# A change to a kernel

A Trainium2 kernel in raw Bass. Each change is traced through the code before it is run; then its result is given, and at the end why.

## The inputs

From the reference program:

~~~python
D_MODEL = 1024
BATCH = 1
SEQ = 128
DEPTH = 2
DEC_BATCH = 1
DEC_SEQ = 256
PAST_LEN = 128
GRID_W = 64
N_HEADS = 8
N_KV_HEADS = 2
HEAD_DIM = 64
GQA_GROUP = N_HEADS // N_KV_HEADS
AXIS_ROPE_DIM = HEAD_DIM // 2
ROPE_THETA = 10000.0
Q_BLOCK = 128
ATT_Q = N_HEADS * HEAD_DIM
ATT_KV = N_KV_HEADS * HEAD_DIM
CONV_CH = 512
CONV_K = 31
FOURIER_GROUPS = 4
FOURIER_GROUP_CH = 128
FOURIER_CH = FOURIER_GROUPS * FOURIER_GROUP_CH
SGU_GROUPS = 4
SGU_GROUP_CH = 128
SGU_CH = SGU_GROUPS * SGU_GROUP_CH
CHUNK = 128
FFN_DIM = 2816
N_SUBLAYERS = 3
N_MOD = 3 * N_SUBLAYERS
EVEN_IN = ATT_Q + 2 * ATT_KV + 2 * CONV_CH
EVEN_OUT = ATT_Q + CONV_CH
ODD_IN = FOURIER_CH + 2 * SGU_CH
ODD_OUT = FOURIER_CH + SGU_CH
N_EVEN = (DEPTH + 1) // 2
N_ODD = DEPTH // 2
RMS_EPS = 1e-6
LN_EPS = 1e-5
kernel_name = 'hybrid_diffusion_prefix_trunk_step'
_drawn_inputs = setup_inputs
def setup_inputs(seed: int = 0) -> dict:
    key = jax.random.key(seed)
    ks = jax.random.split(key, 25)
    def nrm(k, shape, s):
        return jax.random.normal(k, shape, jnp.float32) * s
    return {
        'x_prompt': nrm(ks[0], (BATCH, SEQ, D_MODEL), 1.0),
        'x_sample': nrm(ks[1], (DEC_BATCH, DEC_SEQ, D_MODEL), 1.0),
        'cache_k': nrm(ks[2], (DEC_BATCH, N_EVEN, PAST_LEN, N_KV_HEADS, HEAD_DIM), 1.0),
        'cache_v': nrm(ks[3], (DEC_BATCH, N_EVEN, PAST_LEN, N_KV_HEADS, HEAD_DIM), 1.0),
        'c': nrm(ks[4], (DEC_BATCH, D_MODEL), 1.0),
        'c_ctx': nrm(ks[5], (D_MODEL,), 1.0),
        'w_mod': nrm(ks[6], (DEPTH, D_MODEL, N_MOD * D_MODEL), 0.3 * D_MODEL ** -0.5),
        'b_mod': nrm(ks[7], (DEPTH, N_MOD * D_MODEL), 0.01),
        'norm_g': 1.0 + nrm(ks[8], (DEPTH, N_SUBLAYERS, D_MODEL), 0.05),
        'ffn_w_in': nrm(ks[9], (DEPTH, 2, D_MODEL, 2 * FFN_DIM), D_MODEL ** -0.5),
        'ffn_w_out': nrm(ks[10], (DEPTH, 2, FFN_DIM, D_MODEL), FFN_DIM ** -0.5),
        'ev_w_in': nrm(ks[11], (N_EVEN, D_MODEL, EVEN_IN), D_MODEL ** -0.5),
        'ev_w_out': nrm(ks[12], (N_EVEN, EVEN_OUT, D_MODEL), EVEN_OUT ** -0.5),
        'q_norm_g': 1.0 + nrm(ks[13], (N_EVEN, HEAD_DIM), 0.05),
        'k_norm_g': 1.0 + nrm(ks[14], (N_EVEN, HEAD_DIM), 0.05),
        'conv_w': nrm(ks[15], (N_EVEN, CONV_K, CONV_CH), CONV_K ** -0.5),
        'conv_b': nrm(ks[16], (N_EVEN, CONV_CH), 0.01),
        'conv_norm_g': 1.0 + nrm(ks[17], (N_EVEN, CONV_CH), 0.05),
        'conv_norm_b': nrm(ks[18], (N_EVEN, CONV_CH), 0.01),
        'od_w_in': nrm(ks[19], (N_ODD, D_MODEL, ODD_IN), D_MODEL ** -0.5),
        'od_w_out': nrm(ks[20], (N_ODD, ODD_OUT, D_MODEL), ODD_OUT ** -0.5),
        'sgu_norm_g': 1.0 + nrm(ks[21], (N_ODD, SGU_CH), 0.05),
        'sgu_norm_b': nrm(ks[22], (N_ODD, SGU_CH), 0.01),
        'sgu_w': nrm(ks[23], (N_ODD, SGU_GROUPS, CHUNK, CHUNK), CHUNK ** -0.5),
        'sgu_b': 1.0 + nrm(ks[24], (N_ODD, SGU_GROUPS, CHUNK), 0.01),
    }
def setup_inputs(seed=0):
    import zlib
    import numpy as np
    out = dict(_drawn_inputs(seed))
    spreads = {}
    factors = {'cache_k': 8.0,
     'cache_v': 8.0,
     'b_mod': 3.836,
     'q_norm_g': 8.0,
     'conv_b': 8.0,
     'conv_norm_g': 8.0,
     'conv_norm_b': 8.0,
     'sgu_norm_g': 8.0,
     'sgu_norm_b': 8.0,
     'sgu_b': 8.0}
    for name, (base, spread) in spreads.items():
        noise = np.random.default_rng([zlib.crc32(name.encode()), seed]).standard_normal(out[name].shape)
        drawn = base * np.exp(spread * noise) if base else spread * noise
        out[name] = __import__('jax').numpy.asarray(drawn.astype(out[name].dtype))
    for name, factor in factors.items():
        out[name] = (out[name] * factor).astype(out[name].dtype)
    return out
~~~

## The kernel

This version passes the check below. Parts that the changes do not touch are left out, as marked.

~~~python
from contextlib import ExitStack
import numpy as np
import concourse.bass as bass
import concourse.mybir as mybir
FP32 = mybir.dt.float32
F32R = mybir.dt.float32r
ALU = mybir.AluOpType
ACT = mybir.ActivationFunctionType
AX = mybir.AxisListType
P = 128
D_MODEL, CTX, LAT, PAST = 1024, 128, 256, 128
TOK = CTX + LAT
TT = TOK // P
SEGS = [(0, 0, CTX), (1, CTX, TOK)]
# ... lines 15 to 17 left out
HEADS, KV_HEADS, HD = 8, 2, 64
QT = HEADS * HD // P
GRID_W, THETA = 64, 10000.0
CONV_CH, CONV_K = 512, 31
CT = CONV_CH // P
# ... lines 23 to 37 left out
RING = 4
MRING = 5
TRING = 6
STEP_TILES = [1, 2, 1, 2]
UNIT = 2048
# ... lines 43 to 65 left out
XT_N = TOK + 16
STAGE_BYTES = 2 * FT * TOK * 4
A_BMOD, A_NORM_G, A_ROWS = 0, MODT, MODT + N_SUB * KT
B_BMOD, B_CONV_B = 0, MODT
B_CN_G, B_CN_B, B_SN_G, B_SN_B = (B_CONV_B + CT * i for i in range(1, 5))
# ... lines 71 to 77 stand in the diff
    t = np.arange(LAT)
    row, col = (t // GRID_W).astype(np.float32), (t % GRID_W).astype(np.float32)
    half = HD // 2
    freq = (1.0 / np.float32(THETA) ** (np.arange(0, half, 2, dtype=np.float32) / np.float32(half))).astype(np.float32)
    ang = np.concatenate([row[:, None] * freq, col[:, None] * freq], axis=-1)
    cos = np.repeat(np.cos(ang), 2, axis=1).T
    sin = np.repeat(np.sin(ang), 2, axis=1).T * np.tile([-1.0, 1.0], half)[:, None]
    rope = np.concatenate([swap, np.tile(cos, (2, 1)), np.tile(sin, (2, 1))], axis=1)
# ... lines 86 to 95 stand in the diff
    def column_tiles(u, w, tiles):
        for h, t in enumerate(tiles):
            units[u, :, h] = w[:, t * P:(t + 1) * P].reshape(KT, P, P).transpose(1, 0, 2).reshape(P, HALF)
    def out_block(u, w, kt0, d0):
        for h in range(2):
            block = w[(kt0 + 2 * h) * P:(kt0 + 2 * h + 2) * P, d0 * P:(d0 + 4) * P]
            units[u, :, h] = block.reshape(2, P, 4 * P).transpose(1, 0, 2).reshape(P, HALF)
    for s in (0, 2, 3, 5):
# ... lines 104 to 106 left out
        for t in range(FFN_OUT_UNITS):
            rows = ffn_w_out[layer, which, 2 * t * P:(2 * t + 2) * P]
            units[UNIT0[s] + FT + t] = rows.reshape(2, P, HALF).transpose(1, 0, 2)
    a0 = HEADS * HD // P + 2 * KV_HEADS * HD // P
    tiles = [(a0, a0 + CT), (4, 5), (0, 1), (2, 3), (a0 + 1, a0 + CT + 1), (a0 + 2, a0 + CT + 2), (a0 + 3, a0 + CT + 3)]
    for j, pair in enumerate(tiles):
# ... lines 113 to 122 stand in the diff
    return units.reshape(UNITS, P, UNIT)
def modulation_pairs(w_mod):
    w = w_mod[0, :, 0:2 * D_MODEL].reshape(KT, P, 2, KT, P).transpose(3, 1, 0, 2, 4)
    return np.ascontiguousarray(w, dtype=np.float32).reshape(KT, P, UNIT)
def columns(*vectors):
    return np.ascontiguousarray(np.concatenate([np.asarray(v, np.float32).reshape(-1, P) for v in vectors]).T)
def modulation_rows(w_mod):
    w = w_mod.transpose(0, 2, 1).reshape(2 * MODT, P, D_MODEL)[FIRST_TILES:]
    return np.ascontiguousarray(w, dtype=np.float32)
def build(nc, cache_k, cache_v, c, c_ctx, sgu_w, sgu_b, k_ident, k_rope, k_fourier, w_units, w_pairs, w_rows,
          x_cols, cond_cols, cols_a, cols_b, conv_cols, sgu_rows, conv_quads, y_cols, new_cache_k, new_cache_v):
    ctx = ExitStack()
    with ctx:
        def sb(name, shape, dt=FP32, stack=ctx):
            return stack.enter_context(nc.sbuf_tensor(name, shape, dt))
        def sem(name):
            return ctx.enter_context(nc.semaphore(name))
# ... lines 140 to 142 left out
        w_lo = sb("w_lo", [P, RING, UNIT], F32R)
        w_hi = sb("w_hi", [P, RING, UNIT], F32R)
        m_raw = sb("m_raw", [P, MRING, UNIT])
        x = sb("x", [P, KT, TOK])
        a_hi = sb("a_hi", [P, KT, TOK], F32R)
        a_lo = sb("a_lo", [P, KT, TOK], F32R)
# ... lines 149 to 172 left out
        pick_half = sb("pick_half", [P, 2], stack=r)
        rot = sb("rot", [P, QT + 1, LAT], stack=r)
        kdup = sb("kdup", [P, KV_HEADS, TOK + PAST], stack=r)
        ck_nat = sb("ck_nat", [P, P], stack=r)
        v_nat = sb("v_nat", [P, TT + 1, P], stack=r)
        k_nat = sb("k_nat", [P, P], stack=r)
        q = ExitStack()
        qk_wide = sb("qk_wide", [P, 2 * TT, HD], stack=q)
        q.close()
        prob = sb("prob", [P, 2, TOK], stack=r)
        prob_t = sb("prob_t", [P, 2, TOK], stack=r)
        smax = sb("smax", [P, HEADS * TT], stack=r)
        smaxn = sb("smaxn", [P, HEADS * TT], stack=r)
        ssum = sb("ssum", [P, HEADS * TT], stack=r)
        srec = sb("srec", [P, HEADS * TT], stack=r)
        r.close()
# ... lines 189 to 199 stand in the diff
        bs = sb("bs", [P, CT, P], stack=r)
        r.close()
        sb("stage_room", [P, STAGE_BYTES // 4])
        ident = sb("ident", [P, P])
        ones = sb("ones", [P, P])
# ... lines 205 to 219 left out
        stat = sb("stat", [P, 32])
# ... lines 221 to 223 left out
        n_rms = sb("n_rms", [P, TOK])
        ps = ctx.enter_context(nc.psum_tensor("ps", [P, 8, 512], FP32))
        raw_in = [sem(f"raw_in{i}") for i in range(RING)]
        hi_done = sem("hi_done")
        lo_done = sem("lo_done")
        unit_done = sem("unit_done")
# ... lines 230 to 250 left out
        dve_self = sem("dve_self")
        acc_done = sem("acc_done")
        xt_hi_done, xt_ready, rms_copied, raw_scaled = (sem(n) for n in ("xt_hi_done", "xt_ready", "rms_copied", "raw_scaled"))
# ... lines 254 to 266 left out
        mix_hi, mix_ready = sem("mix_hi"), sem("mix_ready")
        quad_in = [sem(f"quad_in{i}") for i in range(CT - DVE_TILES)]
        quad_ready, quad_used, quad_out, half_scaled = (
            sem(n) for n in ("quad_ready", "quad_used", "quad_out", "half_scaled"))
        ln_mean_done, ln_xc, ln_sq, ln_stat, ln_ms, ln_root, ln_diag, ln_bc, ln_y = (
            sem(n) for n in ("ln_mean_done", "ln_xc", "ln_sq", "ln_stat", "ln_ms", "ln_root",
                             "ln_diag", "ln_bc", "ln_y"))
# ... lines 274 to 282 stand in the diff
        def probs(m):
            return e_sig if m % 2 else prob
        def conv_sum():
            return padded[:, 0, 0:CONV_N]
        def mod_rows(b):
# ... lines 288 to 291 left out
            return mod_rows(TRING + 2)
        def swapped():
            return m_raw[:, 1, 0:(QT + 1) * LAT].rearrange("p (j t) -> p j t", t=LAT)
        def quad_x(i):
# ... lines 296 to 301 stand in the diff
        def _(sp):
            def load_unit(u, i=0):
                sp.wait_ge(unit_done, u + 1 + RING * i)
                sp.dma_start(w_raw[:, slot(u), :].unsqueeze(1),
                             w_units[bass.ds(u + i * RING, 1)].rearrange("u p n -> p u n")).then_inc(raw_in[slot(u)], 16)
# ... lines 307 to 313 left out
            def load_ffn(s):
                u0, n = UNIT0[s], TILE0[s]
                if s == 0:
# ... lines 317 to 324 left out
                    for dst, src in ((vec_b[:], cols_b), (conv_wt[:], conv_cols), (quad_wt[:], conv_quads)):
                        sp.dma_start(dst, src).then_inc(vectors_in, 16)
                    sp.wait_ge(mod_used, MRING)
                    for cnd, src in enumerate((c_ctx.unsqueeze(0), c)):
                        sp.dma_start(cond_row(cnd), src.to_broadcast([P, D_MODEL])).then_inc(rows_in, 16)
# ... lines 330 to 336 left out
                done = 0
# ... lines 338 to 362 left out
            sp.wait_ge(unit_done, RING + UNIT0[1])
            def swap(lo, hi, done):
                for o in range(2):
                    sp.dma_start(swapped()[o:P:2, lo:hi, :], qk[1 - o:P:2, lo:hi, CTX:]).then_inc(done, 16)
            for dst, src in ((rope[:], k_rope), (ck_nat[:], cache_k[0, 0].rearrange("t g d -> t (g d)")),
                             (v_nat[:, TT, :], cache_v[0, 0].rearrange("t g d -> t (g d)"))):
                sp.dma_start(dst, src).then_inc(e_in, 16)
            for n in range(5, M0_UNITS):
# ... lines 371 to 374 left out
                if n == 7:
                    sp.wait_ge(qk_copied, QT + 2)
# ... lines 377 to 408 left out
        def _(pool):
# ... lines 410 to 450 left out
        def _(act):
# ... lines 452 to 457 left out
            def split(u, i=0):
                act.wait_ge(raw_in[slot(u)], 16 * (u // RING + 1) + 16 * i)
                act.wait_ge(unit_done, u + 1 + RING * i)
                nc.scalar.activation(w_hi[:, slot(u), :], w_raw[:, slot(u), :], ACT.Copy).then_inc(hi_done, 1)
            def preload(n, func):
                nc.scalar.activation(warm[:, n:n + 1], ones[:, 0:1], func)
            def norm_stats(n):
# ... lines 465 to 476 left out
                nc.scalar.activation(stat[:, 4:4 + TT], ps[:, 0, 0:TT], ACT.Sqrt, scale=1.0 / D_MODEL,
                                     bias=eps[:]).then_inc(root_done, 1)
            def norm(n, d0=0, d1=KT):
                for d in range(d0, d1):
                    for cnd, lo, hi in SEGS:
                        act.wait_ge(full_done, 2 * (KT * n + d) + cnd + 1)
                        nc.scalar.activation(a_hi[:, d, lo:hi], n_full[:, d, lo:hi], ACT.Identity,
                                             bias=m_shift[:, n, d, cnd:cnd + 1]).then_inc(a_hi_done, 1)
            def raw_norm(n, u0):
# ... lines 486 to 488 left out
                def high(d):
                    act.wait_ge(x_ready, KT * n + d + 1)
                    for cnd, lo, hi in SEGS:
                        ins = nc.scalar.activation(xt_hi[:, d, lo:hi], x[:, d, lo:hi], ACT.Copy,
                                                   scale=m_scale[:, n, d, cnd:cnd + 1])
# ... lines 494 to 501 left out
                nc.scalar.activation(stat[:, 4:4 + TT], ps[:, SUM_BANK_RAW, 0:TT], ACT.Sqrt, scale=1.0 / D_MODEL,
                                     bias=eps[:]).then_inc(root_done, 1)
# ... lines 504 to 509 left out
            def ffn(s):
                u0, f = UNIT0[s], FFN_AT[s]
                def raw_step(t):
                    act.wait_ge(raw_scaled, RAW_AT[s] + t + 1)
                    act.wait_ge(h_ready, FT * f + t + 1)
                    for cnd, lo, hi in SEGS:
                        at = V_COLS + 4 * t + cnd
# ... lines 517 to 565 left out
            def quad_evict(i):
                j = QUAD_TILES[i]
                act.wait_ge(quad_used, QUADS * (i + 1))
                nc.scalar.activation(conv[:, j, :], ps[:, 1, 0:CONV_N], ACT.Identity,
                                     bias=vec_b[:, B_CONV_B + j:B_CONV_B + j + 1]).then_inc(quad_out, 1)
            def qkv_evict(n):
                act.wait_ge(unit_done, RING + u + n + 1)
                for h in range(2):
# ... lines 574 to 576 left out
                    src = ps[:, QKV_BANK[n] + h, 0:TOK]
# ... lines 578 to 602 left out
            nc.scalar.activation(stat_row[:, 0:30], stat[:, 0:30], ACT.Sqrt).then_inc(qk_root, 1)
# ... lines 604 to 608 left out
            for g in range(KV_HEADS):
                for o in range(2):
                    nc.scalar.activation(kdup[o * HD:(o + 1) * HD, g, 0:TOK], qk[g * HD:(g + 1) * HD, QT, :],
                                         ACT.Copy, scale=HD ** -0.5).then_inc(kdup_done, 1)
            act.wait_ge(e_t, 2)
            nc.scalar.activation(k_nat[:], ps[:, 3, 0:P], ACT.Copy).then_inc(e_tc, 1)
# ... lines 615 to 619 left out
            def mix_high(j):
                act.wait_ge(pv_done, TT * (j + 1))
                nc.scalar.activation(a_hi[:, j, :], ps[:, 0, 0:TOK], ACT.Copy).then_inc(mix_hi, 1)
            def width(m):
                return CTX if m % TT == 0 else LAT + PAST
            def flipped_copy(m):
                if m:
                    act.wait_ge(pv_done, m)
                for h in range(2):
                    act.wait_ge(pt_done, 2 * m + h + 1)
                    nc.scalar.activation(prob_t[:, h, 0:width(m)], ps[:, 6 + h, 0:width(m)], ACT.Copy).then_inc(pt_copied, 1)
            for m in range(PAIR_STEPS):
# ... lines 632 to 636 left out
                for h in range(2):
                    n = 2 * m + h
                    ins = nc.scalar.activation(probs(m)[:, h, 0:width(m)], ps[:, SCORE_BANK[m % 2] + h, 0:width(m)], ACT.Exp,
                                               bias=smaxn[:, n:n + 1], scale=stat_row[:, n:n + 1], accum_out=ssum[:, n:n + 1])
# ... lines 641 to 646 left out
                nc.scalar.activation(probs(m)[:, 0, 0:width(m)], probs(m)[:, 0, 0:width(m)], ACT.Copy,
                                     scale=srec[:, 2 * m:2 * m + 1]).then_inc(prob_done, 1)
# ... lines 649 to 655 left out
            def layer_norm_root(m, src):
# ... lines 657 to 661 left out
                nc.scalar.activation(stat_row[:, 0:TT], stat[:, 0:TT], ACT.Sqrt).then_inc(ln_root, 1)
            layer_norm_root(0, qk)
            preload(8, ACT.Silu)
            for j in range(CT):
                act.wait_ge(ln_y, j + 1)
                nc.scalar.activation(qk[:, j, :], qk_sq[:, j, :], ACT.Silu, bias=vec_b[:, B_CN_B + j:B_CN_B + j + 1],
                                     scale=vec_b[:, B_CN_G + j:B_CN_G + j + 1]).then_inc(ln_out, 1)
                act.wait_ge(ln_out, j + 1)
                nc.scalar.activation(a_hi[:, QT + j, :], qk[:, j, :], ACT.Copy).then_inc(mix_hi, 1)
# ... lines 671 to 676 left out
            raw_norm(3, UNIT0[3])
            ffn(3)
            u = UNIT0[4]
            raw_norm(4, u)
            for j in range(CT):
# ... lines 682 to 693 stand in the diff
                act.wait_ge(ln_xc, CT + tt + 1)
                nc.scalar.activation(o_vn[:, tt, :], o_v[:, tt, :], ACT.Square,
# ... lines 696 to 724 stand in the diff
            raw_norm(5, UNIT0[5])
            ffn(5)
        @block.vector
        def _(dve):
            self_n = [0]
            def mark(ins):
                ins.then_inc(dve_self, 1)
                self_n[0] += 1
                return self_n[0]
            def split(u, i=0):
                dve.wait_ge(hi_done, u + 1 + RING * i)
                nc.vector.tensor_tensor(w_lo[:, slot(u), :], w_raw[:, slot(u), :], w_hi[:, slot(u), :].bitcast(FP32),
                                        ALU.subtract).then_inc(lo_done, 1)
# ... lines 738 to 742 left out
            def first_modulation(k):
                dve.wait_ge(cols_done, k + 1)
                nc.vector.tensor_scalar(m_shift[:, 0, k, :], ps[:, 7, 0:2], vec_a[:, A_BMOD + k:A_BMOD + k + 1], None, ALU.add)
                nc.vector.tensor_scalar(m_scale[:, 0, k, :], ps[:, 7, 2:4], scale_bias[:, k:k + 1],
                                        vec_a[:, A_NORM_G + k:A_NORM_G + k + 1], ALU.add, ALU.mult).then_inc(first_mods, 1)
            def mod_tile(n, i=0):
# ... lines 749 to 752 left out
                for cnd, out, done in ((0, row_products(), half_used), (1, mod_rows(n % TRING), tile_used)):
                    nc.vector.scalar_tensor_tensor(
                        out, mod_rows(n % TRING), 1.0, cond_row(cnd), ALU.mult, ALU.mult,
                        accum_out=mod_cols[:, bass.ds(FIRST_TILES + n + step * i, 1), cnd]).then_inc(done, 1)
            def mod_ready(tiles):
                dve.wait_ge(tile_used, TRING + tiles - FIRST_TILES)
            def bias(s, which):
                layer, m = s // 3, 3 * (s % 3) + which
                v, base = (vec_a, A_BMOD) if layer == 0 else (vec_b, B_BMOD)
# ... lines 762 to 765 left out
            def modulation_in(s):
                mod_ready((3 * s + 2) * KT)
                mark(nc.vector.tensor_tensor(m_shift[:, s], raw_mod(s, 0), bias(s, 0), ALU.add))
                dve.wait_ge(dve_self, mark(nc.vector.tensor_tensor(m_scale[:, s], raw_mod(s, 1), bias(s, 1), ALU.add)))
                g = vec_a[:, A_NORM_G + s * KT:A_NORM_G + (s + 1) * KT].unsqueeze(2).to_broadcast([P, KT, 2])
                dve.wait_ge(dve_self, mark(nc.vector.scalar_tensor_tensor(
                    m_scale[:, s], m_scale[:, s], 1.0, g, ALU.add, ALU.mult)))
            def modulation_gate(s):
                mod_ready(3 * (s + 1) * KT)
                n = mark(nc.vector.tensor_tensor(m_gate[:, s], raw_mod(s, 2), bias(s, 2), ALU.add))
                dve.wait_ge(dve_self, n)
                if s % 3 != 1:
                    dve.wait_ge(dve_self, mark(nc.vector.tensor_scalar(m_gate[:, s], m_gate[:, s], 0.5, None, ALU.mult)))
# ... lines 779 to 785 left out
            def inverse_rms(n):
                dve.wait_ge(root_done, n + 1)
                nc.vector.reciprocal(stat[:, 8:8 + TT], stat[:, 4:4 + TT]).then_inc(rms_done, 1)
            def scaled(n, d):
                for cnd, lo, hi in SEGS:
# ... lines 791 to 795 left out
                    nc.vector.scalar_tensor_tensor(n_full[:, d, lo:hi], root,
                                                   m_scale[:, n, d, cnd:cnd + 1], x[:, d, lo:hi],
                                                   ALU.mult, ALU.mult).then_inc(full_done, 1)
# ... lines 799 to 843 left out
            def ffn(s):
                u0, f, n = UNIT0[s], FFN_AT[s], TILE0[s]
                def raw_steps():
# ... lines 847 to 852 left out
                    for t in range(2):
                        dve.wait_ge(dve_self, ups[t])
                        dve.wait_ge(silu_done, FT * f + t + 1)
                        for cnd, lo, hi in SEGS:
                            at = V_COLS + 4 * t + 2 + cnd
# ... lines 858 to 882 left out
                done = 0
                for rounds, with_tiles in ROUNDS[s]:
                    with dve.Fori(0, rounds) as i:
                        for b in range(RING):
                            at = n + sum(STEP_TILES[:b])
# ... lines 888 to 1028 left out
            def attention(m):
                width = CTX if m % TT == 0 else LAT + PAST
                bank = SCORE_BANK[m % 2]
                dve.wait_ge(score_done, m + 1)
                at = slice(2 * m, 2 * m + 2)
                dve.wait_ge(dve_self, mark(nc.vector.tensor_reduce(smax[:, at], ps[:, bank:bank + 2, 0:width], axis=AX.X,
                                                                   op=ALU.max)))
                nc.vector.scalar_tensor_tensor(smaxn[:, at], smax[:, at], -1.0, stat_row[:, at], ALU.mult,
                                               ALU.mult).then_inc(max_done, 1)
# ... lines 1038 to 1040 left out
            def scale_second(m):
                width = CTX if m % TT == 0 else LAT + PAST
                dve.wait_ge(rec_done, m + 1)
                nc.vector.tensor_scalar(probs(m)[:, 1, 0:width], probs(m)[:, 1, 0:width], srec[:, 2 * m + 1:2 * m + 2], None,
                                        ALU.mult).then_inc(half_scaled, 1)
            def mix_low(j, src):
                dve.wait_ge(mix_hi, j + 1)
                nc.vector.tensor_tensor(a_lo[:, j, :], src, a_hi[:, j, :].bitcast(FP32), ALU.subtract).then_inc(mix_ready, 1)
# ... lines 1049 to 1055 left out
            for m in range(PAIR_STEPS):
# ... lines 1057 to 1064 left out
                if m == PAIR_STEPS - 2:
                    dve.wait_ge(conv_done, DVE_TILES)
                    a = mark(nc.vector.tensor_tensor(conv_sum(), conv[:, 0, :], conv[:, 2, :], ALU.add))
                    dve.wait_ge(dve_self, a)
                    dve.wait_ge(quad_out, 1)
                    a = mark(nc.vector.tensor_tensor(conv_sum(), conv_sum(), conv[:, 1, :], ALU.add))
            dve.wait_ge(dve_self, a)
            dve.wait_ge(quad_out, 2)
            nc.vector.tensor_tensor(conv_sum(), conv_sum(), conv[:, 3, :], ALU.add).then_inc(conv_summed, 1)
# ... lines 1074 to 1081 left out
            def layer_norm_scale(m, sums, diag):
                dve.wait_ge(ln_stat, m + 1)
                nc.vector.tensor_scalar(stat[:, 0:TT], sums, 1.0 / CONV_CH, LN_EPS, ALU.mult, ALU.add).then_inc(ln_ms, 1)
                dve.wait_ge(ln_root, m + 1)
                dve.wait_ge(dve_self, mark(nc.vector.reciprocal(stat[:, 8:8 + TT], stat_row[:, 0:TT])))
# ... lines 1087 to 1094 left out
            for j in range(CT):
                nc.vector.tensor_tensor(qk_sq[:, j, :].rearrange("p (a b) -> p a b", a=TT),
                                        qk[:, j, :].rearrange("p (a b) -> p a b", a=TT),
                                        ps[:, 1:1 + TT, TOK:], ALU.mult).then_inc(ln_y, 1)
            for j in range(CT):
                mix_low(QT + j, qk[:, j, :])
# ... lines 1101 to 1104 left out
            def mixed(d):
                if d % 4 < 3:
                    dve.wait_ge(y_done, (KT - 1) + (d // 4) * 3 + d % 4 + 1)
                else:
                    dve.wait_ge(unit_done, RING + UNIT0[1] + 10 + d // 4)
                residual(1, d)
            raw_boundary(2, mixed)
            ffn(2)
            ffn(3)
# ... lines 1114 to 1120 stand in the diff
            for tt in range(TT):
                nc.vector.tensor_scalar(o_v[:, tt, :], o_v[:, tt, :], stat[:, 4 + tt:5 + tt], None, ALU.add).then_inc(ln_xc, 1)
            split(u + 5)
            dve.wait_ge(ln_sq, CT + TT)
            nc.vector.tensor_scalar(stat[:, 8:8 + TT], stat[:, 8:8 + TT], 1.0 / CONV_CH, LN_EPS, ALU.mult, ALU.add
# ... lines 1126 to 1128 left out
            dve.wait_ge(dve_self, mark(nc.vector.reciprocal(stat[:, 12:12 + TT], stat_row[:, 0:TT])))
            for tt in range(TT):
                a = mark(nc.vector.scalar_tensor_tensor(o_vn[:, tt, :], o_v[:, tt, :], stat[:, 12 + tt:13 + tt], o_g[:, 0, :],
                                                        ALU.mult, ALU.mult))
                dve.wait_ge(dve_self, a)
# ... lines 1134 to 1142 stand in the diff
                                                 ps[:, SGU_BANK[g], 0:TOK].rearrange("p (a b) -> p a b", a=TT),
                                                 bs[:, g:g + 1, :].to_broadcast([P, TT, P]), ALU.add))
                dve.wait_ge(dve_self, a)
                nc.vector.tensor_tensor(o_sq[:, g, :], o_sq[:, g, :], o_u[:, g, :], ALU.mult).then_inc(o_bias, 1)
            for g in range(CT):
# ... lines 1148 to 1159 stand in the diff
            split(u + 11)
            modulation_in(5)
            def mixed_again(d):
                if d % 4 < 3:
                    dve.wait_ge(y_done, 3 * (KT - 1) + 6 + (d // 4) * 3 + d % 4 + 1)
                else:
                    dve.wait_ge(unit_done, RING + u + 9 + d // 4)
# ... lines 1167 to 1170 left out
        def _(pe):
            mm = nc.tensor.matmul
            def three(out, whi, wlo, mhi, mlo, start, stop):
                mm(out, whi, mhi, start=start, stop=False)
                mm(out, whi, mlo, start=False, stop=False)
# ... lines 1176 to 1178 left out
            def in_unit(u, banks, i=0, within={}, n=None):
                pe.wait_ge(lo_done, RING + u + 1 + RING * i)
                for k in range(KT):
                    if n:
                        pe.wait_ge(a_ready, KT * n + k + 1)
                    if k in within:
                        within[k]()
                    for h in range(2):
                        ins = three(ps[:, banks + h, 0:TOK], tile_of(w_hi, u, h * KT + k), tile_of(w_lo, u, h * KT + k),
                                    a_hi[:, k, :], a_lo[:, k, :], k == 0, k == KT - 1)
                ins.then_inc(unit_done, 1)
            def first_unit(u, banks, n):
                for k in range(KT):
                    pe.wait_ge(a_ready, KT * n + k + 1)
                    if k == 0:
                        pe.wait_ge(lo_done, RING + u + 1)
# ... lines 1195 to 1197 left out
                ins.then_inc(unit_done, 1)
            def raw_units(u, n):
                for m in range(2):
                    pe.wait_ge(lo_done, RING + u + m + 1)
                pe.wait_ge(x_ready, KT * n + 4)
                for k in range(KT):
                    pe.wait_ge(xt_ready, KT * (n - 2) + k + 1)
                    for m in range(2):
# ... lines 1206 to 1208 left out
                        if k == KT - 1:
                            ins.then_inc(unit_done, 1)
# ... lines 1211 to 1306 left out
            def proj_out(u, kt0, d0, last, ready, order=range(4), beside={}):
                pe.wait_ge(lo_done, RING + u + 1)
                for n, d in enumerate(order):
                    for k in range(4):
                        if n == 0:
                            pe.wait_ge(mix_ready, ready + k + 1)
                        at = k * 4 + d
                        ins = three(ps[:, d0 + d, 0:TOK], tile_of(w_hi, u, at), tile_of(w_lo, u, at),
                                    a_hi[:, kt0 + k, :], a_lo[:, kt0 + k, :], not last and k == 0, last and k == 3)
                    if last:
                        ins.then_inc(y_done if d < 3 else unit_done, 1)
                    if n in beside:
                        beside[n]()
                if not last:
                    ins.then_inc(unit_done, 1)
            def proj_out_by_row(u, kt0, d0, ready):
                pe.wait_ge(lo_done, RING + u + 1)
                for k in range(4):
                    pe.wait_ge(mix_ready, ready + k + 1)
                    for d in range(4):
                        at = k * 4 + d
# ... lines 1328 to 1448 left out
            def values(m):
# ... lines 1450 to 1452 left out
                if tt == 0 and j >= 1:
                    pe.wait_ge(mix_ready, j)
# ... lines 1455 to 1476 left out
            def variances(m, sq, bank):
                pe.wait_ge(ln_added, (CT - 1) * (m + 1))
                token_sums(ps[:, bank, :], sq[:, 0, :], 0, True).then_inc(ln_stat, 1)
# ... lines 1480 to 1488 left out
            def spread_beside():
                pe.wait_ge(ln_diag, 1)
                for tt in range(TT):
                    ins = mm(ps[:, 1 + tt, TOK:], ones[:], e_diag[:, tt, :], start=False, stop=False, skip_group_check=True)
                ins.then_inc(ln_bc, 1)
            proj_out(u + 7, 0, 0, False, 0, (2, 3, 1, 0), {0: means_beside})
            pe.wait_ge(ln_xc, CT)
            proj_out(u + 8, 0, 4, False, 0, (1, 2, 3, 0), {0: variances_beside, 1: spread_beside})
            pe.wait_ge(ln_y, CT)
            proj_out_by_row(u + 9, 4, 0, QT)
            proj_out(u + 10, 4, 4, True, QT)
            ffn(2)
            ffn(3)
# ... lines 1502 to 1565 stand in the diff
            proj_out(u + 9, 0, 4, True, 3 * QT)
# ... lines 1567 to 1577 stand in the diff
ADDED = KT - 2
SUMMED = [0, ADDED - 1] + [ADDED - 1 + (KT - 1) * n for n in range(1, 5)]
SUM_BANK_RAW, BC_BANK_RAW = 6, 7
RAW_AT = {2: 0, 3: 2, 4: 4, 5: 8}
V_COLS = 16
BUSY_OPENING = 22
IDLE_BANK, BUSY_SUMS, BUSY_SPREAD = 1, 2, 6
SCORE_BANK = [4, 2]
PAIR_STEPS = QT * TT
# ... lines 1587 to 1628 left out
~~~

## The check

Each version is built for the chip and then run in the instruction-level simulator with its race detector on. The run must end, and the outputs must be finite and agree with the reference within bounds. A version can fail by a data race, a semaphore race, a deadlock, NaN or inf, wrong values, a read of memory that it has not written, or a refusal by the build. The simulator fills memory that was never written with NaN and refuses most reads of bytes that still belong to an earlier tile.

## Change 1, to the kernel above

~~~diff
--- before.py
+++ after.py
@@ -71,7 +71,8 @@
 B_QG = B_CONV_B + 5 * CT
 B_KG, B_ROWS = B_QG + 1, B_QG + 2
 R_SWAP, R_COS, R_SIN, R_N = 0, P, P + LAT, P + 2 * LAT
-F_CH, F_LAT, F_CTX, F_N = 0, 2 * P, 2 * P + 4 * LAT, 2 * P + 4 * LAT + 2 * P
+F_CH, F_LAT, F_CTX, F_N = 0, 2 * P, 2 * P + 2 * LAT, 2 * P + 2 * LAT + CTX
+EVEN = {LAT: LAT // 2 + 1, CTX: CTX // 2 + 1}
 def shape_constants():
     ident = np.eye(P, dtype=np.float32)
     swap = ident.reshape(P // 2, 2, P)[:, ::-1].reshape(P, P)
@@ -86,10 +87,12 @@
     def dft(n):
         a = 2 * np.pi * (np.outer(np.arange(n), np.arange(n)) % n) / n
         return np.cos(a), np.sin(a)
+    def half_dft(n):
+        c, s = dft(n)
+        return np.concatenate([c[:, :n // 2 + 1], s[:, 1:n // 2]], axis=1)
     cc, cs = dft(P)
-    lc, ls = dft(LAT)
-    lat = np.concatenate([lc[0:P], -ls[0:P], lc[P:], -ls[P:]], axis=1)
-    fourier = np.concatenate([cc, cs, lat, cc, -cs], axis=1)
+    lat = half_dft(LAT)
+    fourier = np.concatenate([cc, -cs, lat[0:P], lat[P:], half_dft(CTX)], axis=1)
     return (ident, np.ascontiguousarray(rope, dtype=np.float32), np.ascontiguousarray(fourier, dtype=np.float32))
 def weight_units(ffn_w_in, ffn_w_out, ev_w_in, ev_w_out, od_w_in, od_w_out):
     units = np.empty((UNITS, P, 2, HALF), np.float32)
@@ -113,10 +116,11 @@
         column_tiles(UNIT0[1] + j, ev_w_in[0], pair)
     for j, (kt0, d0) in enumerate(((0, 0), (0, 4), (4, 0), (4, 4))):
         out_block(UNIT0[1] + CT + 3 + j, ev_w_out[0], kt0, d0)
-    for j, base in ((0, 0), (1, 2), (4, 4), (5, 6)):
+    for j, base in ((0, 4), (1, 6)):
         column_tiles(UNIT0[4] + j, od_w_in[0], (base, base + 1))
-    for j in range(2):
-        rows = od_w_in[0, 4 * j * P:4 * (j + 1) * P, 2 * CONV_CH:3 * CONV_CH]
+    for j in range(4):
+        part = 2 if j < 2 else 0
+        rows = od_w_in[0, 4 * (j % 2) * P:4 * (j % 2 + 1) * P, part * CONV_CH:(part + 1) * CONV_CH]
         units[UNIT0[4] + 2 + j] = rows.reshape(4, P, CONV_CH).transpose(1, 0, 2).reshape(P, 2, HALF)
     for j, (kt0, d0) in enumerate(((4, 4), (4, 0), (0, 0), (0, 4))):
         out_block(UNIT0[4] + 6 + j, od_w_out[0], kt0, d0)
@@ -189,11 +193,12 @@
         r = ExitStack()
         o_g = sb("o_g", [P, 2, CONV_CH], stack=r)
         o_v = sb("o_v", [P, TT, CONV_CH], stack=r)
-        o_f = sb("o_f", [P, CT, TOK], stack=r)
         o_u = sb("o_u", [P, CT, TOK], stack=r)
+        o_f = sb("o_f", [P, TT, CONV_CH], stack=r)
         o_sq = sb("o_sq", [P, CT, TOK], stack=r)
         o_vn = sb("o_vn", [P, TT, CONV_CH], stack=r)
-        o_z = sb("o_z", [P, TT, 2 * CONV_CH], stack=r)
+        o_half = sb("o_half", [P, CT, TOK], stack=r)
+        o_four = sb("o_four", [P, CT, TOK], stack=r)
         fourier = sb("fourier", [P, F_N], stack=r)
         ws_nat = sb("ws_nat", [P, CT, P], stack=r)
         ws_t = sb("ws_t", [P, CT, P], stack=r)
@@ -274,9 +279,10 @@
         ln_out = sem("ln_out")
         conv_summed, v_copied, rows_ready = sem("conv_summed"), sem("v_copied"), sem("rows_ready")
         ln_added = sem("ln_added")
-        o_in, o_copied, o_t, o_tc, o_z_done, o_z_copied, o_sgu, o_bias, o_four = (
-            sem(n) for n in ("o_in", "o_copied", "o_t", "o_tc", "o_z_done", "o_z_copied", "o_sgu", "o_bias",
-                             "o_four"))
+        o_in, o_copied, o_t, o_tc, f_copied, half_done, half_copied, o_sgu, o_bias = (
+            sem(n) for n in ("o_in", "o_copied", "o_t", "o_tc", "f_copied", "half_done", "half_copied", "o_sgu", "o_bias"))
+        lat_dft, ctx_dft, even_copied, four_done = (
+            sem(n) for n in ("lat_dft", "ctx_dft", "even_copied", "four_done"))
         block = ctx.enter_context(nc.Block())
         def slot(u):
             return u % RING
@@ -296,6 +302,21 @@
             return m_raw[:, i, 0:GROUPS * QUAD_N].rearrange("p (g n) -> p g n", g=GROUPS)
         def quad_w(i):
             return m_raw[:, 2, i * UNIT // 2:(i + 1) * UNIT // 2].rearrange("p (q c) -> p q c", c=COND_GROUP)
+        def even_part(g, n, src):
+            lo, hi = (256, 384) if n == CTX else (0, 256)
+            return src[:, g:g + 2, lo:lo + EVEN[n]]
+        def odd_part(g, n, src):
+            lo, hi = (256, 384) if n == CTX else (0, 256)
+            return src[:, g:g + 2, lo + EVEN[n]:hi]
+        def dft_out(g, n, odd):
+            if n == CTX:
+                bank, at = CTX_DFT_BANK, g // 2 * 256
+            else:
+                bank, at = LAT_DFT_BANK[g // 2], 0
+            lo, width = (2 * EVEN[n], n // 2 - 1) if odd else (0, EVEN[n])
+            return ps[:, bank, at + lo:at + lo + 2 * width].rearrange("p (a b) -> p a b", a=2)
+        def mirrored(g, lo, n):
+            return o_four[:, g:g + 2, lo + n - 1:lo + n // 2:-1]
         def first_pair(k):
             return m_raw[:, k, :] if k < MRING else p_raw[:, k - MRING, :]
         @block.sync
@@ -682,12 +703,12 @@
                 act.wait_ge(raw_scaled, RAW_AT[4] + j + 1)
                 for cnd, lo, hi in SEGS:
                     at = V_COLS + 2 * j + cnd
-                    ins = nc.scalar.activation(o_f[:, j, lo:hi], o_f[:, j, lo:hi], ACT.Identity, bias=stat[:, at:at + 1])
+                    ins = nc.scalar.activation(o_u[:, j, lo:hi], o_u[:, j, lo:hi], ACT.Identity, bias=stat[:, at:at + 1])
                 ins.then_inc(o_copied, 1)
             split(u + 4)
             act.wait_ge(unit_done, RING + u + 4)
             for tt in range(TT):
-                nc.scalar.activation(o_v[:, tt, :], ps[:, V_BANK + tt, :], ACT.Copy,
+                nc.scalar.activation(o_v[:, tt, :], ps[:, V_BANK[tt], :], ACT.Copy,
                                      accum_out=stat[:, tt:tt + 1]).then_inc(v_copied, 1)
             split(u + 5)
             for tt in range(TT):
@@ -696,29 +717,28 @@
                                      accum_out=stat[:, 8 + tt:9 + tt]).then_inc(ln_sq, 1)
             act.wait_ge(ln_ms, 2)
             nc.scalar.activation(stat_row[:, 0:TT], stat[:, 8:8 + TT], ACT.Sqrt).then_inc(ln_root, 1)
-            def u_evict(j):
-                act.wait_ge(unit_done, RING + u + j + 1)
-                for h in range(2):
-                    nc.scalar.activation(o_u[:, 2 * (j - 4) + h, :], ps[:, U_BANK[j] + h, 0:TOK], ACT.Copy).then_inc(o_copied, 1)
             split(u + 6)
-            u_evict(4)
+            split(u + 7)
             act.wait_ge(o_t, 1)
             nc.scalar.activation(ws_t[:], ps[:, WS_BANK, :].rearrange("p (a b) -> p a b", a=CT), ACT.Copy).then_inc(o_tc, 1)
-            split(u + 7)
-            u_evict(5)
-            for n in range(2 * TT):
-                act.wait_ge(o_z_done, n + 1)
-                nc.scalar.activation(o_z[:, n // 2, (n % 2) * 512:(n % 2 + 1) * 512], ps[:, O_ZBANK[n], :],
-                                     ACT.Copy).then_inc(o_z_copied, 1)
-            split(u + 8)
+            act.wait_ge(unit_done, RING + u + 6)
+            for tt in range(TT):
+                nc.scalar.activation(o_f[:, tt, :], ps[:, F_BANK[tt], :], ACT.Copy).then_inc(f_copied, 1)
             for g in range(CT):
                 act.wait_ge(o_bias, g + 1)
                 nc.scalar.activation(a_hi[:, CT + g, :], o_sq[:, g, :], ACT.Copy).then_inc(mix_hi, 1)
+                act.wait_ge(half_done, g + 1)
+                nc.scalar.activation(o_half[:, g, :], ps[:, HALF_BANK[g], 0:TOK], ACT.Copy).then_inc(half_copied, 1)
+            for g in range(0, CT, 2):
+                for n, done in ((LAT, lat_dft), (CTX, ctx_dft)):
+                    act.wait_ge(done, g // 2 + 1)
+                    lo = CTX if n == LAT else 0
+                    nc.scalar.activation(o_four[:, g:g + 2, lo:lo + EVEN[n]], dft_out(g, n, False), ACT.Copy,
+                                         scale=float(n * P) ** -0.5).then_inc(even_copied, 1)
+            split(u + 8)
             for g in range(CT):
-                act.wait_ge(o_four, g + 1)
-                for _, lo, hi in SEGS:
-                    nc.scalar.activation(a_hi[:, g, lo:hi], ps[:, FOUR_BANK[g], lo:hi], ACT.Copy,
-                                         scale=float((hi - lo) * P) ** -0.5).then_inc(mix_hi, 1)
+                act.wait_ge(four_done, g // 2 + 1)
+                nc.scalar.activation(a_hi[:, g, :], o_four[:, g, :], ACT.Copy).then_inc(mix_hi, 1)
             split(u + 9)
             split(u + 10)
             split(u + 11)
@@ -1114,7 +1134,7 @@
             u = UNIT0[4]
             raw_norm(4, u)
             for j in range(CT):
-                nc.vector.tensor_tensor(o_f[:, j, :], ps[:, j, 0:TOK], n_rms[:], ALU.mult).then_inc(raw_scaled, 1)
+                nc.vector.tensor_tensor(o_u[:, j, :], ps[:, j, 0:TOK], n_rms[:], ALU.mult).then_inc(raw_scaled, 1)
             split(u + 4)
             dve.wait_ge(v_copied, TT)
             dve.wait_ge(dve_self, mark(nc.vector.tensor_scalar(stat[:, 4:4 + TT], stat[:, 0:TT], -1.0 / CONV_CH, None, ALU.mult)))
@@ -1134,9 +1154,8 @@
                 nc.vector.tensor_tensor(o_vn[:, tt, :], o_vn[:, tt, :], o_g[:, 1, :], ALU.add).then_inc(ln_out, 1)
             split(u + 6)
             split(u + 7)
-            split(u + 8)
             dve.wait_ge(o_in, 16 * (2 + CT))
-            dve.wait_ge(o_copied, 8)
+            dve.wait_ge(o_copied, CT)
             for g in range(CT):
                 dve.wait_ge(o_sgu, g + 1)
                 a = mark(nc.vector.tensor_tensor(o_sq[:, g, :].rearrange("p (a b) -> p a b", a=TT),
@@ -1148,12 +1167,21 @@
                 dve.wait_ge(mix_hi, 2 * QT + g + 1)
                 nc.vector.tensor_tensor(a_lo[:, CT + g, :], o_sq[:, g, :], a_hi[:, CT + g, :].bitcast(FP32),
                                         ALU.subtract).then_inc(mix_ready, 1)
+            split(u + 8)
+            for g in range(0, CT, 2):
+                dve.wait_ge(even_copied, g + 2)
+                for n in (LAT, CTX):
+                    lo, scale = CTX if n == LAT else 0, float(n * P) ** -0.5
+                    even = o_four[:, g:g + 2, lo + 1:lo + n // 2]
+                    a = mark(nc.vector.scalar_tensor_tensor(mirrored(g, lo, n), dft_out(g, n, True), -scale, even,
+                                                            ALU.mult, ALU.add))
+                    dve.wait_ge(dve_self, a)
+                    ins = nc.vector.scalar_tensor_tensor(even, dft_out(g, n, True), scale, even, ALU.mult, ALU.add)
+                ins.then_inc(four_done, 1)
             for g in range(CT):
-                dve.wait_ge(mix_hi, 2 * QT + CT + 2 * g + 2)
-                for _, lo, hi in SEGS:
-                    ins = nc.vector.scalar_tensor_tensor(a_lo[:, g, lo:hi], ps[:, FOUR_BANK[g], lo:hi], float((hi - lo) * P) ** -0.5,
-                                                         a_hi[:, g, lo:hi].bitcast(FP32), ALU.mult, ALU.subtract)
-                ins.then_inc(mix_ready, 1)
+                dve.wait_ge(mix_hi, 2 * QT + CT + g + 1)
+                nc.vector.tensor_tensor(a_lo[:, g, :], o_four[:, g, :], a_hi[:, g, :].bitcast(FP32),
+                                        ALU.subtract).then_inc(mix_ready, 1)
             modulation_gate(4)
             split(u + 9)
             split(u + 10)
@@ -1502,64 +1530,52 @@
             u = UNIT0[4]
             raw_units(u, 4)
             pe.wait_ge(rms_copied, 3)
-            def value_unit(q):
-                pe.wait_ge(lo_done, RING + u + 2 + q + 1)
+            def row_unit(v, q, banks):
+                pe.wait_ge(lo_done, RING + v + 1)
                 for k in range(4):
                     kt = 4 * q + k
                     pe.wait_ge(a_ready, KT * 4 + kt + 1)
-                    whi, wlo = (w[:, slot(u + 2 + q), k * CONV_CH:(k + 1) * CONV_CH] for w in (w_hi, w_lo))
+                    whi, wlo = (w[:, slot(v), k * CONV_CH:(k + 1) * CONV_CH] for w in (w_hi, w_lo))
                     for tt in range(TT):
                         tok = slice(tt * P, (tt + 1) * P)
-                        out = ps[:, V_BANK + tt, :]
+                        out = ps[:, banks[tt], :]
                         mm(out, a_hi[:, kt, tok], whi, start=kt == 0, stop=False)
                         mm(out, a_hi[:, kt, tok], wlo, start=False, stop=False)
                         ins = mm(out, a_lo[:, kt, tok], whi, start=False, stop=kt == KT - 1)
                 ins.then_inc(unit_done, 1)
-            value_unit(0)
-            value_unit(1)
+            row_unit(u + 2, 0, V_BANK)
+            row_unit(u + 3, 1, V_BANK)
             pe.wait_ge(raw_scaled, RAW_AT[4] + CT)
-            in_unit(u + 4, U_BANK[4])
+            row_unit(u + 4, 0, F_BANK)
             pe.wait_ge(o_in, 16 * (2 + CT))
             for g in range(CT):
                 ins = nc.tensor.transpose(ps[:, WS_BANK, g * P:(g + 1) * P], ws_nat[:, g, :], ident[:])
             ins.then_inc(o_t, 1)
-            in_unit(u + 5, U_BANK[5])
+            row_unit(u + 5, 1, F_BANK)
             pe.wait_ge(v_copied, TT)
-            pe.wait_ge(o_copied, CT)
-            for n in range(2 * TT):
-                tt, h = n // 2, n % 2
-                if O_ZBANK[n] == WS_BANK:
-                    pe.wait_ge(o_tc, 1)
-                elif O_ZBANK[n] < V_BANK:
-                    pe.wait_ge(o_copied, CT + 2)
-                for gg in range(2):
-                    ins = mm(ps[:, O_ZBANK[n], gg * 2 * P:(gg + 1) * 2 * P], o_f[:, 2 * h + gg, tt * P:(tt + 1) * P],
-                             fourier[:, F_CH:F_CH + 2 * P], start=True, stop=True)
-                ins.then_inc(o_z_done, 1)
+            pe.wait_ge(o_tc, 1)
             pe.wait_ge(ln_out, CT + TT)
-            pe.wait_ge(o_copied, 2 * CT)
             for g in range(CT):
-                if SGU_BANK[g] in O_ZBANK:
-                    pe.wait_ge(o_z_copied, O_ZBANK.index(SGU_BANK[g]) + 1)
                 for tt in range(TT):
                     ins = mm(ps[:, SGU_BANK[g], tt * P:(tt + 1) * P], o_vn[:, tt, g * P:(g + 1) * P], ws_t[:, g, :],
                              start=True, stop=True)
                 ins.then_inc(o_sgu, 1)
-            pe.wait_ge(o_z_copied, 2 * TT)
+            pe.wait_ge(f_copied, TT)
             for g in range(CT):
-                out = ps[:, FOUR_BANK[g], :]
-                for cs in range(2):
-                    z = slice(g * 2 * P + cs * P, g * 2 * P + (cs + 1) * P)
-                    mm(out[:, 0:CTX], o_z[:, 0, z], fourier[:, F_CTX + cs * P:F_CTX + (cs + 1) * P],
-                       start=cs == 0, stop=cs == 1)
-                for cs in range(2):
-                    z = slice(g * 2 * P + cs * P, g * 2 * P + (cs + 1) * P)
-                    for lt in range(2):
-                        at = F_LAT + (2 * lt + cs) * LAT
-                        ins = mm(out[:, CTX:TOK], o_z[:, 1 + lt, z], fourier[:, at:at + LAT],
-                                 start=cs == 0 and lt == 0, stop=cs == 1 and lt == 1)
-                ins.then_inc(o_four, 1)
-            proj_out(u + 6, 4, 4, False, 2 * QT, beside={1: lambda: pe.wait_ge(mix_ready, 3 * QT + 2)})
+                out, ch = ps[:, HALF_BANK[g], :], slice(g * P, (g + 1) * P)
+                mm(out[:, 256:TOK], o_f[:, 0, ch], fourier[:, F_CTX:F_CTX + CTX], start=True, stop=True)
+                for lt in range(2):
+                    ins = mm(out[:, 0:256], o_f[:, 1 + lt, ch], fourier[:, F_LAT + lt * LAT:F_LAT + (lt + 1) * LAT],
+                             start=lt == 0, stop=lt == 1)
+                ins.then_inc(half_done, 1)
+            pe.wait_ge(o_bias, 1)
+            for g in range(0, CT, 2):
+                pe.wait_ge(half_copied, g + 2)
+                for n, done in ((LAT, lat_dft), (CTX, ctx_dft)):
+                    mm(dft_out(g, n, False), fourier[:, F_CH:F_CH + P], even_part(g, n, o_half), start=True, stop=True)
+                    mm(dft_out(g, n, True), fourier[:, F_CH + P:F_CH + 2 * P], odd_part(g, n, o_half), start=True,
+                       stop=True).then_inc(done, 1)
+            proj_out(u + 6, 4, 4, False, 2 * QT)
             pe.wait_ge(mix_ready, 3 * QT + CT)
             proj_out(u + 7, 4, 0, False, 2 * QT)
             proj_out(u + 8, 0, 0, True, 3 * QT)
@@ -1567,11 +1583,10 @@
             ffn(5)
 FFN_AT = {0: 0, 2: 1, 3: 2, 5: 3}
 M_Y = {0: 0, 2: 6, 3: 6, 5: 12}
-V_BANK, WS_BANK = 4, 7
-U_BANK = {4: 0, 5: 2}
-O_ZBANK = [4, 5, 6, 7, 0, 1]
-SGU_BANK = [2, 3, 4, 5]
-FOUR_BANK = [6, 7, 0, 1]
+V_BANK, F_BANK, WS_BANK = [4, 5, 6], [7, 0, 1], 2
+SGU_BANK = [3, 4, 5, 6]
+HALF_BANK = [2, 7, 0, 1]
+LAT_DFT_BANK, CTX_DFT_BANK = [2, 0], 3
 GLU_BANK = [0, 2, 4, 6]
 QKV_BANK = {1: 2, 2: 4, 3: 0}
 BC_BANK_K = 7
~~~

### Trace

1. The hunks, in order.
- Constants: `F_N` becomes 896, and `EVEN` is 129 and 65.
- `half_dft` lays out the `fourier` columns.
- Weight units: u and u+1 hold tiles 4 to 7, u+2 and u+3 hold part 2, u+4 and u+5 hold part 0.
- SBUF: `o_u` moves up, `o_f` becomes token-major, `o_z` is replaced by `o_half` and `o_four`.
- Semaphores: `f_copied`, `half_done`, `half_copied`, `lat_dft`, `ctx_dft`, `even_copied`, `four_done`.
- Helpers: `even_part`, `odd_part`, `dft_out`, `mirrored`.
- ACT: `u_evict` goes; copies of `o_f`, `o_half` and the even halves arrive.
- DVE: `split(u + 8)` moves later and the mirror pass arrives.
- PE: `row_unit`, half DFT, channel DFT.
- Bank tables: V 4,5,6; F 7,0,1; WS 2; SGU 3,4,5,6; HALF 2,7,0,1; LAT 2,0; CTX 3.

2. Table widths. `half_dft(256)` gives 129 cosines and 127 sines, so 256; `half_dft(128)` gives 65 + 63 = 128. The concatenation is 128+128+256+256+128 = 896 = `F_N`. `F_LAT` = 256 and `F_CTX` = 768 agree with that order.

3. Mathematics. The wanted value is Cc·(Cn x) − Sc·(Sn x). The even matmul uses `cc`, the odd one `-cs`. Row k is even plus odd, row n−k is even minus odd. The code writes `mirrored` with `-scale` and `even` with `+scale`, and the even copy carries the same scale. For LAT, `lo`=128: `mirrored` runs 383 down to 257, 127 columns; `even` is 129:256, 127 columns. For CTX the mirror is 127 down to 65, 63 columns, against 1:64. Columns 0 and n/2 keep the even copy. Every column of `o_four` is written. The values are right.

4. Is a backward step legal as a VectorE output? The Trainium skill on VectorE allows step ±1 in its fast-mode conditions, so a negative step exists. The operation has one PSUM input and one SBUF input, which is permitted. Its first instance writes columns disjoint from its inputs, and `dve.wait_ge(dve_self, a)` separates it from the in-place update.

5. Weights. Columns 0:512 are Fourier, 512:1024 u, 1024:1536 v. Tiles 4..7 go to `o_u`, part 2 to V, part 0 to F. `start=kt==0` and `stop=kt == KT - 1` span q=0 and q=1 for each bank set. The math closes.

6. SBUF. In floats, `o_g` is 1024 and `o_v` 1536. `o_u` sits where `o_f` did, and `o_f` where `o_u` did, at 1536 each. `o_half` + `o_four` = 3072 = old `o_z`. `fourier` keeps offset 11776 and ends at 12672. `ws_nat` now lies at 12672..13184, inside the old `fourier` range. The stage has 2·22·384 = 16896 floats, so nothing overflows. The load lines are left out.

7. Bank reuse before the DFT.
- V 4..6 and bank 7 follow `pe.wait_ge(rms_copied, 3)`.
- F banks 0,1 and WS 2 follow `raw_scaled` + CT.
- SGU 3 was a raw bank; 4..6 follow `v_copied`.
- HALF 2 follows `o_tc`, and 7,0,1 follow `f_copied` 3.
These close.

8. Counts and deadlock. ACT `split(u + 7)` needs unit u+3. `f_copied` needs `unit_done` RING+u+6, that is unit u+5, and PE needs only `lo_done` of that unit and `o_in` before it. ACT at g waits `o_bias` g+1 and `half_done` g+1. PE gives `o_sgu` for all g, then `half_done` for all g, with no wait on ACT except `f_copied`. DVE's `split(u + 8)` waits for ACT's, which follows the even copies. Those need `lat_dft` 2 and `ctx_dft` 2, and PE needs only `half_copied` 4 for them. No cycle appears.

9. Mix counts. `mix_hi` is 8, then 12 after the SGU tiles, then 12+g+1, as DVE waits. `mix_ready` reaches 12, then 16. `proj_out(u + 6, ...)` enters bank 4 at `mix_ready` 9, after DVE's whole `o_bias` loop, so banks 4..6 are free; bank 7 is free by `half_copied` 4. `proj_out(u + 7, ...)` enters banks 0..3 only at 16. Closed.

10. DFT layout. LAT even takes 2·129 = 258 columns and odd 254, together exactly 512, in bank 2 for g=0 and bank 0 for g=2. CTX takes 130 + 126 = 256 columns, at 0 for g=0 and 256 for g=2, both in bank 3. Each start clears only bits, and all groups are single matmuls, so no data is lost.

11. First entry into these banks. Bank 2 was `HALF_BANK[0]`, released by `half_copied` 2. Bank 3 was `SGU_BANK[0]`, released by `pe.wait_ge(o_bias, 1)`. Bank 0 was `HALF_BANK[2]`, released by `half_copied` 4. These close.

12. Second entry into bank 3. Does anything hold PE's CTX matmuls for g=2 until ACT has read CTX for g=0? PE at g=2 runs only `pe.wait_ge(half_copied, g + 2)`, value 4. ACT's fourth half copy comes before its even loop, so `half_copied` 4 says nothing of even copies. From then on ACT does LAT g=0 (bank 2), then CTX g=0 reading bank 3 columns 0:130. PE does LAT g=2 (bank 0), then CTX g=2 writing bank 3 columns 256:512. PE never waits `even_copied`. The read and the write touch one bank on all partitions, with no order between them.

13. Are disjoint columns enough? The Trainium skill on PSUM says a TensorE write and a ScalarE read in one bank and quadrant at once collide even at disjoint columns, and that semaphores must guard the bank. The passing code respects this elsewhere: `pe.wait_ge(ln_y, CT)` stands before matmuls into columns 0:TOK of banks whose read part is `TOK:`. Timing may let ACT finish first, since LAT g=2 streams 512 fp32 columns while ACT copies 258 and then 130. That is not an order.

14. DVE reads of bank 3. They come after `split(u + 8)`, hence after ACT's even copies and both `ctx_dft` increments. DVE therefore meets neither PE nor ACT in bank 3; the step 12 pair is the only one.

15. Weighing. Arithmetic, extents, counts and space close. The one open pair is ACT's read of `dft_out(0, CTX, False)` against PE's write of `dft_out(2, CTX, ...)` in bank 3. The check counts bank conflicts as races. The doubt is that the bytes differ and the overlap in time is narrow; a check by bytes alone would let it pass. The forecast is a PSUM bank conflict in bank 3.

Verdict before the run: it fails with a data race (chance of passing: 42 in 100).

### Result

The version failed with a data race.

~~~text
PsumBankConflict: PSUM bank conflict (core 0): Activation READ(ps) and the earlier PE WRITE(ps) both use PSUM bank 3, partitions 0-31, and nothing orders them: the earlier instruction is PE instruction #5933 and engine Activation is only synchronized with PE instructions through #5929.
Prior Instruction I-8309 :  PE Matmult out=[dt.float32@ps_set+1922:[[4096, 128], [1, 126]]] in=[dt.float32@o_half_set+1089:[[1536, 128], [384, 2], [1, 63]], dt.float32@fourier_set+128:[[896, 128], [1, 128]]] start_tensor_calc=True stop_tensor_calc=True tile_size=(128, 128) tile_position=(0, 0)  update:S[ctx_dft]++1
Current Instruction I-1992 : ACT Activation wait:S[ctx_dft]>=1 out=[dt.float32@o_four_set:[[1536, 128], [384, 2], [1, 65]]] in=[dt.float32@ps_set+1536:[[4096, 128], [1, 130]], 0, 0.0078125, 0] func=ActivationFunctionType.Copy  update:S[even_copied]++1
~~~

## Trying a fix

Step 12 found this fault. PE #5933, the odd CTX matmul of g=2 at `ps` offset 1922, that is bank 3 column 386, is unordered with the Activation read of columns 0:130, which waits only for `ctx_dft` 1. PE needs a wait for the first two even copies before CTX of g=2.

~~~diff
--- before.py
+++ after.py
@@ -1573,4 +1573,6 @@
                 pe.wait_ge(half_copied, g + 2)
                 for n, done in ((LAT, lat_dft), (CTX, ctx_dft)):
+                    if g and n == CTX:
+                        pe.wait_ge(even_copied, g)
                     mm(dft_out(g, n, False), fourier[:, F_CH:F_CH + P], even_part(g, n, o_half), start=True, stop=True)
                     mm(dft_out(g, n, True), fourier[:, F_CH + P:F_CH + 2 * P], odd_part(g, n, o_half), start=True,
~~~

`even_copied` 2 is reached when ACT has read banks 2 and 3 for g=0, so both CTX matmuls of g=2 follow that read. ACT needs only `lat_dft` 1 and `ctx_dft` 1 for it, already issued by PE, so no cycle arises. Increments 3 and 4 follow the counted ones on ACT. DVE reads bank 3 after both writes through `split(u + 8)`. The remaining risk is a fault later in the run or in left-out load lines that the first error hid. Chance of passing: 88 in 100.

The patched version passed the check.

The pass confirms the cause of step 12 and no further fault in the run; the patched version was not run on a chip. The wait cures the fault and adds no order for LAT of g=2. It gives up the overlap of PE's CTX matmuls for g=2, and the PE work behind them, with ACT's two even copies for g=0. Having ACT wait for `ctx_dft` 2 before its first CTX copy would also mend it.

## Why change 1 failed

The rule is the bank rule: the Trainium skill on PSUM measured a TensorE write beside a ScalarE read in one bank and quadrant as a collision, disjoint columns included. Before the change each group's output had its own bank in `FOUR_BANK`, and `o_four` rose only after that bank's last matmul. A chip would be harmed whenever the two accesses overlap; that overlap was not run there.

The trace in hindsight. The forecast was right. Steps 12 and 13 decided it, and both hold; step 10 supplied the layout that the message confirms.

The result settles the doubt in step 15: the check counts the bank, not the bytes. Step 7's bank 7 entry rested on `rms_copied`, whose increment is left out, and step 6 left the load lines open; the pass of the patched version shows no fault at either. Step 4 inferred the legality of the backward output step from a fast-mode condition. The patched version keeps `mirrored` and passed, so the build accepts that output and the simulator ran it with values within bounds. A chip was not run.

To carry over. When a change packs two matmul outputs into disjoint columns of one PSUM bank, on a shared 32-partition quadrant, and another engine drains the first, check that the second matmul waits for that drain or that the drain waits for both matmuls; a wait on an earlier copy by the same engine is not enough.
